# A change to a kernel

A Trainium2 kernel in raw Bass. Each change is traced through the code before it is run; then its result is given, and at the end why.

## The inputs

From the reference program:

~~~python
D_MODEL = 1024
BATCH = 1
SEQ = 1024
DEPTH = 1
DEC_BATCH = 8
DEC_SEQ = 4
PAST_LEN = 8192
PAGE_SIZE = 128
D_A = D_MODEL // 2
H_A = 4
DK = D_A // H_A
DV = D_A // H_A
D_B = D_MODEL - D_A
POOL_WINDOWS = (2, 4, 8, 16)
POOL_GROUP = D_B // len(POOL_WINDOWS)
POOL_HIST = max(POOL_WINDOWS) - 1
D_MIX = D_A + D_B
D_IN = 4 * D_A + D_B
CHUNK = 64
N_EXPERTS = 32
TOP_K = 4
D_FF = 1024
SWIGLU_LIMIT = 7.0
SWIGLU_ALPHA = 1.702
EPS = 1e-6
kernel_name = "hymba_hgrn2_pool_moe_adaln_step"
_drawn_inputs = setup_inputs
def setup_inputs(seed: int = 0) -> dict:
    key = jax.random.key(seed)
    ks = jax.random.split(key, 24)
    f32 = jnp.float32
    nrm = lambda k, shp, s: jax.random.normal(k, shp, f32) * s
    return {
        "x_prompt": nrm(ks[0], (BATCH, SEQ, D_MODEL), 1.0),
        "x_sample": nrm(ks[1], (DEC_BATCH, DEC_SEQ, D_MODEL), 1.0),
        "state_hgrn": nrm(ks[2], (DEPTH, DEC_BATCH, H_A, DK, DV), 0.5),
        "state_pool": nrm(ks[3], (DEPTH, DEC_BATCH, POOL_HIST, D_B), 1.0),
        "c_prompt": nrm(ks[4], (BATCH, D_MODEL), 1.0),
        "c_sample": nrm(ks[5], (DEC_BATCH, D_MODEL), 1.0),
        "w_ada": nrm(ks[6], (DEPTH, D_MODEL, 6 * D_MODEL), 0.5 * D_MODEL ** -0.5),
        "b_ada": nrm(ks[7], (DEPTH, 6 * D_MODEL), 0.02),
        "norm1": 1.0 + nrm(ks[8], (DEPTH, D_MODEL), 0.02),
        "norm2": 1.0 + nrm(ks[9], (DEPTH, D_MODEL), 0.02),
        "w_in": nrm(ks[10], (DEPTH, D_MODEL, D_IN), D_MODEL ** -0.5),
        "lower_bounds": nrm(ks[11], (DEPTH + 1, D_A), 0.5),
        "hgrn_norm": 1.0 + nrm(ks[12], (DEPTH, H_A, DV), 0.02),
        "w_pool": nrm(ks[13], (DEPTH, len(POOL_WINDOWS), POOL_GROUP, POOL_GROUP), POOL_GROUP ** -0.5),
        "pool_scale": 1.0 + nrm(ks[14], (DEPTH, D_B), 0.1),
        "w_out": nrm(ks[15], (DEPTH, D_MIX, D_MODEL), D_MIX ** -0.5),
        "w_router": nrm(ks[16], (DEPTH, D_MODEL, N_EXPERTS), D_MODEL ** -0.5),
        "b_router": nrm(ks[17], (DEPTH, N_EXPERTS), 0.01),
        "w_gu": nrm(ks[18], (DEPTH, N_EXPERTS, D_MODEL, 2 * D_FF), D_MODEL ** -0.5),
        "b_gu": nrm(ks[19], (DEPTH, N_EXPERTS, 2 * D_FF), 0.02),
        "w_down": nrm(ks[20], (DEPTH, N_EXPERTS, D_FF, D_MODEL), D_FF ** -0.5),
        "b_down": nrm(ks[21], (DEPTH, N_EXPERTS, D_MODEL), 0.02),
        "final_norm": 1.0 + nrm(ks[22], (D_MODEL,), 0.02),
    }
def setup_inputs(seed=0):
    import zlib
    import numpy as np
    out = dict(_drawn_inputs(seed))
    spreads = {}
    factors = {'norm1': 3.156,
     'norm2': 3.0,
     'hgrn_norm': 5.531,
     'b_router': 20.056,
     'b_gu': 8.0,
     'b_down': 42.403,
     'final_norm': 7.897}
    for name, (base, spread) in spreads.items():
        noise = np.random.default_rng([zlib.crc32(name.encode()), seed]).standard_normal(out[name].shape)
        drawn = base * np.exp(spread * noise) if base else spread * noise
        out[name] = __import__('jax').numpy.asarray(drawn.astype(out[name].dtype))
    for name, factor in factors.items():
        out[name] = (out[name] * factor).astype(out[name].dtype)
    return out
~~~

## The kernel

This version passes the check below. Parts that the changes do not touch are left out, as marked.

~~~python
from contextlib import ExitStack
import concourse.bass as bass
from concourse import mybir
F32 = mybir.dt.float32
F32R = mybir.dt.float32r
I32 = mybir.dt.int32
U32 = mybir.dt.uint32
ALU = mybir.AluOpType
ACT = mybir.ActivationFunctionType
AX = mybir.AxisListType.X
P = 128
D = 1024
KT = D // P
H = 4
HW = H * P
# ... lines 16 to 28 left out
FF = 1024
FT = FF // P
# ... lines 31 to 33 left out
ITEM = P
TAILS = (32, 64)
TAIL = max(TAILS)
REGION = 12 * ITEM
SLOTS = E * REGION
# ... lines 39 to 41 left out
IDLE = 1 + len(TAILS)
# ... lines 43 to 56 left out
def mixing(nc, a, scratch, out, keep):
    s = Signals(nc, "mix")
    with ExitStack() as ctx:
# ... lines 60 to 97 left out
        S = sb("S", [P, HW])
# ... lines 99 to 119 left out
        im = {n: f[:, j * E:(j + 1) * E] for j, n in enumerate(("m", "t", "cum", "le", "lem", "hot"))}
# ... lines 121 to 141 left out
        T0, T1, L0, L1, X0, X1, X2, X3 = (ctx.enter_context(nc.psum_tensor(n, [P, 512], F32))
# ... lines 143 to 158 left out
        def _(sp):
# ... lines 160 to 189 left out
            def store(t):
# ... lines 191 to 195 left out
                sp.sem_inc(s["met"], 1)
# ... lines 197 to 250 left out
        def _(pe):
# ... lines 252 to 264 left out
            def transpose_h(t, T):
                for half, bank in enumerate((T0, T1)):
# ... lines 267 to 273 left out
            def columns(bank, first, m, T, name):
                if m == 0:
                    pe.wait_ge(s[f"w_in{first // HW}"], 16)
                for kt in range(KT):
                    last = pe.matmul(bank[:, m * T:(m + 1) * T], w_in[:, kt, first + m * P:first + (m + 1) * P],
# ... lines 279 to 281 left out
            def rows(bank, first, T, name):
                pe.wait_ge(s[f"w_in{first // HW}"], 16)
                for kt in range(KT):
                    last = pe.matmul(bank[0:T, :], hT[:, kt * T:(kt + 1) * T], w_in[:, kt, first:first + HW],
                                     start=(kt == 0), stop=(kt == KT - 1))
                last.then_inc(s[name], 1)
            def project_fq(m, T):
                bank, first, name = ((X0, HW, "f_mm"), (X1, 0, "q_mm"))[m // H]
                columns(bank, first, m % H, T, name)
# ... lines 291 to 366 left out
            def project_out(t, T):
# ... lines 368 to 370 left out
                for n, bank in enumerate((X0, X1)):
# ... lines 372 to 379 left out
            def route(t, T):
                for half, bank in enumerate((T0, T1)):
# ... lines 382 to 474 left out
        def _(act):
# ... lines 476 to 481 left out
            def norm(src, T, col, done, tag):
# ... lines 483 to 485 left out
                act.activation(rs[0:T, col:col + 1], ss[0:T, col:col + 1], ACT.Sqrt, scale=1.0 / D, bias=eps[0:T, :]).then_inc(s["root" + tag], 1)
# ... lines 487 to 535 left out
            def norm_o(t, T):
# ... lines 537 to 543 left out
                act.activation(rs[0:T, 2:2 + H], ss[0:T, 2:2 + H], ACT.Sqrt, scale=1.0 / P, bias=eps[0:T, :]).then_inc(s["rooto"], 1)
# ... lines 545 to 547 left out
            def soften(t, T):
                act.wait_ge(s["nmax"], t + 1)
                act.activation(sm[0:T, 1:5], top[0:T, 0:TOPK], ACT.Exp, bias=sm[0:T, 0:1], accum_out=sm[0:T, 5:6]).then_inc(s["etop"], 1)
# ... lines 551 to 645 left out
        def _(dve):
# ... lines 647 to 689 left out
            def levels(t, T, blocks):
                n, base = H * T, t * LV
                def take(i):
# ... lines 693 to 695 left out
                    dve.sem_inc(s["met"], 1)
# ... lines 697 to 700 left out
                for i, B in enumerate(blocks):
# ... lines 702 to 734 left out
            def residual(t, T):
                dve.wait_ge(s["xr_in"], t * 16 + 16)
                dve.wait_ge(s["h2_out"], t * 16 + 16)
                for j, bank in enumerate((X0, X1)):
# ... lines 739 to 757 left out
            def choose(t, T):
                done = t + 1
                dve.wait_ge(s["lg"], done)
                dve.sem_inc(s["met"], 1)
# ... lines 762 to 829 left out
            dve.sem_inc(s["h2_out"], 16)
            dve.sem_inc(s["slotc_free"], 1)
# ... lines 832 to 963 left out
        def _(pool):
# ... lines 965 to 967 left out
            def levels(t, T, blocks):
                n = H * T
                for i, B in enumerate(blocks):
# ... lines 971 to 974 left out
            def keys(t, T):
                pool.wait_ge(s["f"], t + 1)
                pool.sem_inc(s["met"], 1)
# ... lines 978 to 988 left out
            def windows(t, T, nb, src):
# ... lines 990 to 996 left out
                for g, w in enumerate(WINDOWS):
# ... lines 998 to 1005 left out
                    pool.sem_inc(s["met"], 1)
# ... lines 1007 to 1016 left out
            def carry(t):
                pool.wait_ge(s["pool_d"], t + 1)
                pool.sem_inc(s["met"], 1)
# ... lines 1020 to 1023 left out
            def list_slots(t, T):
                pool.wait_ge(s["slotc"], t + 1)
                pool.sem_inc(s["met"], 1)
# ... lines 1027 to 1029 left out
            def listed(t):
                pool.wait_ge(s["listed"], 64 * t + 64)
                pool.sem_inc(s["slotc_free"], 1)
# ... lines 1033 to 1100 left out
            for g, w in enumerate(WINDOWS):
# ... lines 1102 to 1105 left out
            pool.sem_inc(s["carried"], 1)
# ... lines 1107 to 1116 left out
                tile(t, P)
            tile(TILES - 1, NS)
            t, T, n = TILES, NS, H * NS
            levels(t, T, BLOCKS_S)
            decay_q(t, T)
            pool.wait_ge(s["pool_mm"], t)
            windows(t, T, NB, vxs)
            pool.wait_ge(s["g_mm"], t + 1)
            pool.memset(Qz, 0.0).then_inc(s["c0"], 1)
            pool.wait_ge(s["v"], t + 1)
            for j in range(NB):
                last = pool.tensor_scalar(Vz[:, j, :], v[0:NS, :], seqmask[:, j:j + 1], 0.0, ALU.mult, ALU.add)
            last.then_inc(s["Vz"], 1)
            pool.wait_ge(s["c0"], 8)
            pool.wait_ge(s["qb"], t + 1)
            for j in range(NB):
                last = pool.tensor_copy(Qz.rearrange("p (h b t) -> p h b t", h=H, b=NB)[:, :, j, j * TS:(j + 1) * TS],
                                        qb[:, 0:n].rearrange("p (h t) -> p h t", h=H)[:, :, j * TS:(j + 1) * TS])
            last.then_inc(s["Qz"], 1)
            list_slots(t - 1, P)
            listed(t - 1)
            list_slots(t, T)
            pool.wait_ge(s["listed"], 64 * (TILES + 1))
    s.clear()
def experts(nc, a, scratch, keep):
    s = Signals(nc, "moe")
    GU, GRAINS, RING = 2 * KT, 3 * KT, 8
    ORDER = [(kt, b) for kt in range(4) for b in range(2)] + [(kt, b) for b in range(2) for kt in range(4, KT)]
    TAILED = {6: (0, 1, 2), 11: (3, 4, 5, 6, 7)}
    FREED = [max(ORDER.index((kt, 1)), *(q for q, kts in TAILED.items() if kt in kts)) + 1 for kt in range(KT)]
    DN = KT // 2
    with ExitStack() as ctx:
        def sb(name, shape, dt=F32):
            return ctx.enter_context(nc.sbuf_tensor(name, shape, dt))
        def ps(name):
            return ctx.enter_context(nc.psum_tensor(name, [P, 512], F32))
        raw = [sb(f"raw{c}", [P, 2, 1024]) for c in range(KT + DN)]
        hi = [sb(f"hi{j}", [P, 2, 512], F32R) for j in range(RING)]
        lo = [sb(f"lo{j}", [P, 2, 512], F32R) for j in range(RING)]
        table = sb("table", [1, (ITEMS + 2) * 3], I32)
        identm = keep["ident"]
        bgu = sb("bgu", [P, 2 * FF], F32R)
        eye = sb("eye", [P, E])
        sel = sb("sel", [P, P], F32R)
        idx = sb("idx", [P, 3], I32)
        spark = sb("spark", [1, 2])
        nxt = sb("nxt", [P, 3], I32)
        now = sb("now", [P, 3], I32)
        idx_t = sb("idx_t", [P, 3], I32)
        nxt_t = sb("nxt_t", [P, 3], I32)
        idx_u = sb("idx_u", [P, 3], I32)
        nxt_u = sb("nxt_u", [P, 3], I32)
        now_u = sb("now_u", [P, 3], I32)
        now_t = sb("now_t", [P, 3], I32)
        xg_t = sb("xg_t", [TAIL, D])
        xs_t = sb("xs_t", [P, KT * TAIL])
        xg = sb("xg", [P, D])
        xs = sb("xs", [P, KT, 2, P], F32R)
        sig, pair = sb("sigm", [P, 512]), sb("pair", [P, FF])
        gate, up = pair[:, 0:512], pair[:, 512:1024]
        act1 = sb("actm", [P, FF])
        aT = sb("aT", [P, FT, 2, P], F32R)
        y = act1
        act_t = act1[:, 512:1024]
        pg = [[ps(f"pg{u}{b}") for b in range(2)] for u in range(2)]
        py = [ps("py0"), ps("py1")]
        pt = [ps("pt0"), ps("pt1")]
        block = ctx.enter_context(nc.Block())
        gu_view = a["w_gu"][0].rearrange("e (k p) n -> e k p n", p=P)
        dn_view = a["w_down"][0].rearrange("e (k p) n -> e p k n", p=P)
        def field(eng, i, c, top):
            return eng.value_load(table[0:1, bass.ds(i * 3 + c, 1)], min_val=0, max_val=top)
        def rounds(eng, body):
            with eng.Fori(0, ITEMS // BLOCK) as block:
                with eng.If(field(eng, block * BLOCK, 0, IDLE) < IDLE):
                    with eng.Fori(block * (BLOCK // GROUP), block * (BLOCK // GROUP) + BLOCK // GROUP) as group:
                        with eng.If(field(eng, group * GROUP, 0, IDLE) < IDLE):
                            with eng.Fori(group * GROUP, group * GROUP + GROUP) as i:
                                cls = field(eng, i, 0, IDLE)
                                with eng.If(cls < IDLE):
# ... lines 1197 to 1204 stand in the diff
                    with eng.If(cls < 2):
                        body(i, TAILS[0])
                    with eng.Else():
                        body(i, TAILS[1])
            rounds(eng, choose)
        def chunk(q):
            return ORDER[q][0] if q < GU else KT + (q - GU) // 2
        def part(T, u):
            return slice(None) if T == TAILS[0] else u
        def per_group(T):
            return T * FF // P
        def aT_t(T):
            return xs_t[:, 0:KT * T].rearrange("p (c t) -> p c t", t=P)
        def grain(q):
            if q < GU:
                return raw[chunk(q)][:, :, ORDER[q][1] * 512:(ORDER[q][1] + 1) * 512]
            return raw[chunk(q)][:, q % 2, :].rearrange("p (u n) -> p u n", u=2)
        def wait_used(eng, i, q):
            if q < GRAINS - 1:
                eng.wait_ge(s["used"], i * (GRAINS - 1) + q + 1)
            else:
                eng.wait_ge(s["y_mm1"], i + 1)
        @block.sync
        def _(sp):
            sp.dma_start(table[:, :], scratch["table"].rearrange("i c -> (i c)").unsqueeze(0)).then_inc(s["table"], 16)
            for half in range(2):
                sp.dma_start(raw[KT + DN - 1][half * E:(half + 1) * E, :, :].rearrange("e u n -> e (u n)"), a["b_gu"][0]).then_inc(s["b_in"], 16)
            sp.wait_ge(s["table"], 16)
            def load(e, c):
                if c < KT:
                    dst, src = raw[c][:, :, :].rearrange("p u n -> p (u n)"), gu_view[bass.ds(e, 1), c].rearrange("o p n -> (o p) n")
                else:
                    dst, src = raw[c][:, :, :], dn_view[bass.ds(e, 1), :, 2 * (c - KT):2 * (c - KT) + 2, :].rearrange("o p k n -> (o p) k n")
                sp.dma_start(dst, src).then_inc(s[f"raw{c}"], 16)
            e0 = field(sp, 0, 1, E - 1)
            for c in range(KT + DN):
                if c == KT + DN - 1:
                    sp.wait_ge(s["bgu"], 1)
                load(e0, c)
            def reload(i, e_next, c):
                if c < KT:
                    wait_used(sp, i, FREED[c] - 1)
                else:
                    wait_used(sp, i, GU + 2 * (c - KT) + 1)
                load(e_next, c)
            def item(i):
                e_next = field(sp, i + 1, 1, E - 1)
                for c in range(RING // 2):
                    reload(i, e_next, c)
                with sp.If(field(sp, i + 1, 0, IDLE) < IDLE):
                    for c in range(RING // 2, KT + DN):
                        reload(i, e_next, c)
            each_item(sp, item)
        @block.gpsimd
        def _(pool):
            pool.wait_ge(s["table"], 16)
            def load_slots(item):
                first = field(pool, item, 2, SLOTS - ITEM - TAIL)
                pool.dma_start(idx[:, :], scratch["slots"][bass.ds(first, P), :]).then_inc(s["idx"], 16)
                for T, rows in zip(TAILS, (idx_t, idx_u)):
                    for g in range(P // T):
                        pool.dma_start(rows[g * T:(g + 1) * T, :], scratch["slots"][bass.ds(first + P, T), :]).then_inc(s["idx"], 16)
            def gather(item):
                pool.wait_ge(s["idx"], item * 112 + 112)
# ... lines 1269 to 1274 stand in the diff
                pool.wait_ge(s["xg"], item * 16 + 16)
                pool.wait_ge(s["xg_t"], item * 16 + 16)
                pool.sem_inc(s["met"], 1)
                pool.tensor_copy(nxt[:, :], idx[:, :])
                pool.tensor_copy(nxt_t[:, :], idx_t[:, :])
                pool.tensor_copy(nxt_u[:, :], idx_u[:, :]).then_inc(s["nxt"], 1)
                pool.wait_ge(s["nxt"], item + 1)
# ... lines 1282 to 1292 stand in the diff
                pool.tensor_copy(now[:, :], nxt[:, :])
# ... lines 1294 to 1299 stand in the diff
                    pool.sem_inc(s["met"], 1)
                    pool.indirect_dma_start(scratch["acc"][:, :], bass.IndirectOffsetOnAxis(ap=now_u[0:tail, 1:2], axis=0),
                                            pair[0:tail, :], None, compute_op=ALU.add).then_inc(s["y_out"], 16)
                pool.wait_ge(s["y0"], i + 2)
                pool.wait_ge(s["y1"], i + 2)
                pool.sem_inc(s["met"], 1)
                pool.indirect_dma_start(scratch["acc"][:, :], bass.IndirectOffsetOnAxis(ap=now[:, 1:2], axis=0),
                                        y[:, :], None, compute_op=ALU.add).then_inc(s["y_out"], 16 if tail else 32)
                with pool.If(field(pool, i + 1, 0, IDLE) == IDLE):
                    pool.wait_ge(s["y_out"], i * 32 + 64)
                    pool.wait_ge(s["idx"], i * 112 + 336)
                    pool.sem_inc(s["met"], 1)
            per_class(pool, item)
        @block.tensor
        def _(pe):
            def transpose_rows(item, half):
                if half == 0:
                    pe.wait_ge(s["xg"], item * 16 + 16)
                else:
                    pe.wait_ge(s["xlo"], item * 2 + 1)
                for c in range(4):
                    last = pe.transpose(pt[1][:, c * P:(c + 1) * P], xg[:, (half * 4 + c) * P:(half * 4 + c + 1) * P], identm[:, :])
                last.then_inc(s["x_ps"], 1)
            def transpose_act(i, b):
                pe.wait_ge(s["act"], i * 2 + b + 1)
                for c in range(4):
                    last = pe.transpose(pt[0][:, c * P:(c + 1) * P], act1[:, (b * 4 + c) * P:(b * 4 + c + 1) * P], identm[:, :])
                last.then_inc(s["aT_ps"], 1)
            def down_hi(kt, n):
                q = GU + kt
                pe.matmul(py[n][:, :], aT[:, kt, 0, :], hi[q % RING][:, n, :], start=(kt == 0), stop=False)
                pe.matmul(py[n][:, :], aT[:, kt, 0, :], lo[q % RING][:, n, :], start=False, stop=False)
            def down_lo(kt, n):
                return pe.matmul(py[n][:, :], aT[:, kt, 1, :], hi[(GU + kt) % RING][:, n, :], start=False, stop=(kt == KT - 1))
            def tail_rows(i, T):
                pe.wait_ge(s["xg_t"], i * 16 + 16)
                pe.sem_inc(s["met"], 1)
                for kt in range(KT):
                    last = pe.transpose(pt[0][:, kt * T:(kt + 1) * T], xg_t[0:T, kt * P:(kt + 1) * P], identm[0:T, 0:T])
                last.then_inc(s["xt_ps"], 1)
            def tail_bias(T):
                W = per_group(T)
                for u in range(W // 256):
                    for g in range(P // T):
                        pe.matmul(py[u][g * T:(g + 1) * T, :], sel[:, 0:T].bitcast(F32),
                                  bgu[:, :].rearrange("e (u n) -> e u n", u=2)[:, part(T, u), g * W:(g + 1) * W].bitcast(F32), start=True, stop=False)
            def tail_up(kt, T):
                W = per_group(T)
                for u in range(W // 256):
                    for g in range(P // T):
                        last = pe.matmul(py[u][g * T:(g + 1) * T, :], xs_t[:, kt * T:(kt + 1) * T], raw[kt][:, part(T, u), g * W:(g + 1) * W],
                                         start=False, stop=(kt == KT - 1))
                return last
            def tail_act(i, T):
                pe.wait_ge(s["act_t"], i + 1)
                for c in range(per_group(T) // P):
                    last = pe.transpose(pg[0][0][:, c * P:(c + 1) * P], act_t[:, c * P:(c + 1) * P], identm[:, :])
                last.then_inc(s["aTt_ps"], 1)
            def tail_down(kt, T):
                W = per_group(T)
                g, c = kt // (W // P), kt % (W // P)
                for n in range(P // T):
# ... lines 1362 to 1385 stand in the diff
                        pe.wait_ge(s["y1"], i + 1)
                        pe.sem_inc(s["met"], 1)
                        tail_bias(tail)
                    if tail:
                        for k in TAILED.get(q, ()):
# ... lines 1391 to 1402 stand in the diff
                transpose_rows(i + 1, 0)
# ... lines 1404 to 1433 stand in the diff
                        down_hi(kt, n)
                        last = down_lo(kt, n)
                        if n and kt == KT - 2:
                            last.then_inc(s["used"], 1)
                    last.then_inc(s[f"y_mm{n}"], 1)
            pe.wait_ge(s["table"], 16)
# ... lines 1440 to 1446 stand in the diff
                act.wait_ge(s[f"raw{chunk(q % GRAINS)}"], (i + q // GRAINS) * 16 + 16)
                if q >= RING:
                    wait_used(act, i, q - RING)
                act.activation(hi[q % RING][:, :, :], grain(q % GRAINS), ACT.Copy).then_inc(s["hi"], 1)
            def rows_hi(item, half):
                act.wait_ge(s["x_ps"], item * 2 + half + 1)
                act.activation(xs[:, half * 4:half * 4 + 4, 0, :], pt[1][:, :].rearrange("p (k t) -> p k t", k=4), ACT.Copy).then_inc(s["xhi"], 1)
            def squash(i, b):
                act.wait_ge(s["gate"], i * 2 + b + 1)
                act.activation(sig[:, :], gate[:, :], ACT.Sigmoid, scale=ALPHA).then_inc(s["sig"], 1)
            def act_cols(i, b):
                act.wait_ge(s["aT_ps"], i * 2 + b + 1)
                act.activation(aT[:, b * 4:b * 4 + 4, 0, :], pt[0][:, :].rearrange("p (k t) -> p k t", k=4), ACT.Copy).then_inc(s["aT"], 1)
            def item(i, tail):
                act.activation(spark[:, 1:2], spark[:, 0:1], ACT.Sigmoid)
                if tail:
                    act.wait_ge(s["xt_ps"], i + 1)
                    act.activation(xs_t[:, 0:KT * tail], pt[0][:, 0:KT * tail], ACT.Copy).then_inc(s["xt"], 1)
                for q in range(RING, GU + 3):
                    split_hi(i, q)
                if not tail:
                    for name in ("xt", "sig_t", "aT_t", "y_t"):
                        act.sem_inc(s[name], 1)
                if tail:
                    act.wait_ge(s["gate_t"], i + 1)
                    act.activation(sig[:, 0:per_group(tail)], gate[:, 0:per_group(tail)], ACT.Sigmoid, scale=ALPHA).then_inc(s["sig_t"], 1)
                squash(i, 0)
                for q in range(GU + 3, GU + 5):
                    split_hi(i, q)
                act_cols(i, 0)
                if tail:
                    act.wait_ge(s["aTt_ps"], i + 1)
                    act.activation(aT_t(tail), pg[0][0][:, 0:per_group(tail)].rearrange("p (c t) -> p c t", t=P), ACT.Copy).then_inc(s["aT_t"], 1)
                squash(i, 1)
                rows_hi(i + 1, 0)
                split_hi(i, GU + 5)
                split_hi(i, GU + 6)
                act_cols(i, 1)
                rows_hi(i + 1, 1)
                split_hi(i, GU + 7)
                if tail:
                    act.wait_ge(s["yt_mm"], i + 1)
                    T, W = tail, per_group(tail)
                    for n in range(P // T):
                        last = act.activation(pair[0:T, n * W:(n + 1) * W], pg[1][0][n * T:(n + 1) * T, 0:W], ACT.Copy)
                    last.then_inc(s["y_t"], 1)
                for q in range(RING):
                    split_hi(i, GRAINS + q)
                act.wait_ge(s["y_mm0"], i + 1)
                act.wait_ge(s["y_out"], i * 32 + 32)
                act.activation(y[:, 0:512], py[0][:, :], ACT.Copy).then_inc(s["y0"], 1)
                act.wait_ge(s["y_mm1"], i + 1)
                act.activation(y[:, 512:1024], py[1][:, :], ACT.Copy).then_inc(s["y1"], 1)
            act.wait_ge(s["spark"], 1)
            act.sem_inc(s["y0"], 1)
            act.sem_inc(s["y_t"], 1)
            act.wait_ge(s["b_in"], 32)
            act.wait_ge(s["b_zero"], 1)
            act.activation(bgu[:, :], raw[KT + DN - 1][:, :, :].rearrange("e u n -> e (u n)"), ACT.Copy).then_inc(s["bgu_hi"], 1)
            act.wait_ge(s["table"], 16)
            for half in range(2):
                rows_hi(0, half)
            for q in range(RING):
                split_hi(0, q)
            per_class(act, item)
        @block.vector
        def _(dve):
            def split_lo(i, q):
                dve.wait_ge(s["hi"], i * GRAINS + q + 1)
                dve.tensor_tensor(lo[q % RING][:, :, :], grain(q % GRAINS), hi[q % RING][:, :, :].bitcast(F32), ALU.subtract).then_inc(s["lo"], 1)
            def rows_lo(item, half):
                dve.wait_ge(s["xhi"], item * 2 + half + 1)
                dve.tensor_tensor(xs[:, half * 4:half * 4 + 4, 1, :], pt[1][:, :].rearrange("p (k t) -> p k t", k=4),
                                  xs[:, half * 4:half * 4 + 4, 0, :].bitcast(F32), ALU.subtract).then_inc(s["xlo"], 1)
            def swiglu(i, b, tail):
                wait_used(dve, i, (GU - 4 if b == 0 else GU) - 1)
                if b:
                    dve.wait_ge(s["act"], i * 2 + 1)
                else:
                    dve.wait_ge(s["act_t"], i + 1)
                    dve.wait_ge(s["y_out"], i * 32 + 32)
                dve.tensor_scalar(gate[:, :], pg[0][b][:, :], LIMIT, None, ALU.min).then_inc(s["gate"], 1)
                dve.tensor_scalar(up[:, :], pg[1][b][:, :], -LIMIT, LIMIT, ALU.max, ALU.min).then_inc(s["up"], 1)
# ... lines 1530 to 1534 left out
                dve.wait_ge(s["up"], i * 2 + b + 3)
                if tail and b:
                    dve.wait_ge(s["aTt_ps"], i + 1)
                dve.scalar_tensor_tensor(out=act1[:, b * 512:(b + 1) * 512], in0=up[:, :], scalar=1.0, in1=gate[:, :],
                                         op0=ALU.add, op1=ALU.mult).then_inc(s["act"], 1)
            def swiglu_tail(i, T):
# ... lines 1541 to 1544 left out
                dve.wait_ge(s["gt_mm"], i + 1)
                dve.wait_ge(s["y_out"], i * 32 + 32)
                dve.tensor_scalar(gate[:, 0:W], gate_ps, LIMIT, None, ALU.min).then_inc(s["gate_t"], 1)
                dve.tensor_scalar(up[:, 0:W], up_ps, -LIMIT, LIMIT, ALU.max, ALU.min).then_inc(s["up_t"], 1)
# ... lines 1549 to 1554 left out
                dve.scalar_tensor_tensor(out=act_t[:, 0:W], in0=up[:, 0:W], scalar=1.0, in1=gate[:, 0:W],
                                         op0=ALU.add, op1=ALU.mult).then_inc(s["act_t"], 1)
            def act_lo(i, b):
                dve.wait_ge(s["aT"], i * 2 + b + 1)
                dve.tensor_tensor(aT[:, b * 4:b * 4 + 4, 1, :], pt[0][:, :].rearrange("p (k t) -> p k t", k=4),
                                  aT[:, b * 4:b * 4 + 4, 0, :].bitcast(F32), ALU.subtract).then_inc(s["alo"], 1)
            def select(item):
                e = field(dve, item, 1, E - 1)
                dve.tensor_copy(sel[:, :].unsqueeze(1), eye[:, bass.ds(e, 1)].unsqueeze(2).broadcast_to([P, 1, P])).then_inc(s["sel"], 1)
            def item(i, tail):
                for q in range(RING, GU + 3):
                    split_lo(i, q)
                if tail:
                    swiglu_tail(i, tail)
                else:
                    for name in ("gate_t", "up_t", "glu_t", "act_t"):
                        dve.sem_inc(s[name], 1)
                swiglu(i, 0, tail)
                for q in range(GU + 3, GU + 5):
                    split_lo(i, q)
                act_lo(i, 0)
                swiglu(i, 1, tail)
                rows_lo(i + 1, 0)
                split_lo(i, GU + 5)
                split_lo(i, GU + 6)
# ... lines 1580 to 1582 left out
                split_lo(i, GU + 7)
                for q in range(RING):
                    split_lo(i, GRAINS + q)
            dve.memset(spark[:, 0:1], 0.0).then_inc(s["spark"], 1)
            dve.sem_inc(s["y1"], 1)
            dve.sem_inc(s["up"], 2)
            dve.memset(raw[KT + DN - 1][2 * E:P, :, :], 0.0).then_inc(s["b_zero"], 1)
# ... lines 1590 to 1595 left out
            dve.tensor_tensor(bgu[E:2 * E, :], raw[KT + DN - 1][E:2 * E, :, :].rearrange("e u n -> e (u n)"), bgu[E:2 * E, :].bitcast(F32), ALU.subtract).then_inc(s["bgu"], 1)
# ... lines 1597 to 1600 left out
            for q in range(RING):
                split_lo(0, q)
            per_class(dve, item)
    s.clear()
def combination(nc, a, scratch, out, keep):
    s = Signals(nc, "cmb")
    with ExitStack() as ctx:
# ... lines 1608 to 1631 left out
        def _(pe):
# ... lines 1633 to 1637 left out
            for t, T in tiles:
# ... lines 1639 to 1643 left out
                last.then_inc(s["bias"], 1)
        @block.scalar
        def _(act):
# ... lines 1647 to 1656 left out
            for t, T in tiles:
# ... lines 1658 to 1660 left out
                act.activation(r[0:T, t:t + 1], ss[0:T, t:t + 1], ACT.Sqrt, scale=1.0 / D, bias=eps[0:T, :]).then_inc(s["root"], 1)
# ... lines 1662 to 1670 left out
        def _(dve):
            def gather(t, T):
                dve.wait_ge(s["bias"], t + 1)
# ... lines 1674 to 1737 left out
~~~

## The check

Each version is built for the chip and then run in the instruction-level simulator with its race detector on. The run must end, and the outputs must be finite and agree with the reference within bounds. A version can fail by a data race, a semaphore race, a deadlock, NaN or inf, wrong values, a read of memory that it has not written, or a refusal by the build. The simulator fills memory that was never written with NaN and refuses most reads of bytes that still belong to an earlier tile. The race detector takes semaphore waits and drains, with what follows from them, as order. Queue order serves between TensorE's matmuls and transposes, except in the row-tile case below; on another engine it does not order a compute instruction's write after an earlier compute instruction's read, whatever the distance. It also counts as data races, when nothing orders them, two engines on one PSUM bank and 32-partition quadrant, reads included; two matmuls from different row tiles of one tiling mode into one bank and quadrant; and two Pool instructions in which different Q7 cores both read or both write the same 16 partitions, the cores being counted from each operand's start partition. A wait on an engine's compute instruction covers its earlier compute instructions. Most reads of SBUF or PSUM bytes last written under another tensor's name are refused, padding included.

## Change 1, to the kernel above

~~~diff
--- before.py
+++ after.py
@@ -1197,8 +1197,14 @@
                                     body(i, cls)
         def each_item(eng, body):
             rounds(eng, lambda i, cls: body(i))
-        def per_class(eng, body):
+        def per_class(eng, body, head=None, foot=None):
             def choose(i, cls):
+                if head:
+                    head(i)
+                split(i, cls)
+                if foot:
+                    foot(i)
+            def split(i, cls):
                 with eng.If(cls < 1):
                     body(i, 0)
                 with eng.Else():
@@ -1269,6 +1275,7 @@
                 pool.sem_inc(s["met"], 1)
                 pool.indirect_dma_start(xg[:, :], None, scratch["h2"][:, :],
                                         bass.IndirectOffsetOnAxis(ap=idx[:, 0:1], axis=0)).then_inc(s["xg"], 16)
+            def gather_tail():
                 pool.indirect_dma_start(xg_t[:, :], None, scratch["h2"][:, :],
                                         bass.IndirectOffsetOnAxis(ap=idx_u[0:TAIL, 0:1], axis=0)).then_inc(s["xg_t"], 16)
             def rotate(item):
@@ -1282,11 +1289,11 @@
                 load_slots(item + 1)
             load_slots(0)
             gather(0)
+            gather_tail()
             pool.dma_start(now[:, :], scratch["slots"][0:P, :]).then_inc(s["y_out"], 32)
             rotate(0)
             def item(i, tail):
                 pool.wait_ge(s["x_ps"], i * 2 + 2)
-                pool.wait_ge(s["xt_ps"], i + 1)
                 gather(i + 1)
                 pool.wait_ge(s["y_out"], i * 32 + 32)
                 pool.sem_inc(s["met"], 1)
@@ -1294,6 +1301,9 @@
                 pool.tensor_copy(now_t[:, :], nxt_t[:, :])
                 pool.tensor_copy(now_u[:, :], nxt_u[:, :]).then_inc(s["now"], 1)
                 pool.wait_ge(s["now"], i + 1)
+                pool.wait_ge(s["xt_ps"], i + 1)
+                pool.sem_inc(s["met"], 1)
+                gather_tail()
                 rotate(i + 1)
                 if tail:
                     pool.wait_ge(s["y_t"], i + 2)
@@ -1362,24 +1372,54 @@
                     last = pe.matmul(pg[1][0][n * T:(n + 1) * T, 0:W], aT_t(T)[:, c, g * T:(g + 1) * T],
                                      raw[KT + kt // 2][:, kt % 2, n * W:(n + 1) * W], start=(kt == 0), stop=(kt == KT - 1))
                 return last
+            def down_tail(i, first, T):
+                for c in range(2):
+                    pe.wait_ge(s[f"raw{KT + first // 2 + c}"], i * 16 + 16)
+                for k in range(4):
+                    last = tail_down(first + k, T)
+                return last
+            HEAD, FOOT = 4, 4
+            def bias(i, b):
+                if b == 0:
+                    pe.wait_ge(s["sel"], i + 1)
+                    pe.wait_ge(s["xlo"], i * 2 + 2)
+                    pe.wait_ge(s["y_t"], i + 1)
+                pe.wait_ge(s["up"], i * 2 + 1 + b)
+                for u in range(2):
+                    pe.matmul(pg[u][b][:, :], sel[:, :], bgu[:, u * FF + b * 512:u * FF + (b + 1) * 512], start=True, stop=False)
+            def up_grain(i, q):
+                kt, b = ORDER[q]
+                pe.wait_ge(s["lo"], i * GRAINS + q + 1)
+                wh, wl = hi[q % RING], lo[q % RING]
+                for u in range(2):
+                    pe.matmul(pg[u][b][:, :], xs[:, kt, 0, :], wh[:, u, :], start=False, stop=False)
+                    pe.matmul(pg[u][b][:, :], xs[:, kt, 0, :], wl[:, u, :], start=False, stop=False)
+                for u in range(2):
+                    last = pe.matmul(pg[u][b][:, :], xs[:, kt, 1, :], wh[:, u, :], start=False, stop=(kt == KT - 1))
+                last.then_inc(s["used"], 1)
+            def down_grain(i, kt):
+                pe.wait_ge(s["lo"], i * GRAINS + GU + kt + 1)
+                for n in range(2):
+                    down_hi(kt, n)
+                if kt % 4 == 0:
+                    pe.wait_ge(s["alo"], i * 2 + kt // 4 + 1)
+                for n in range(2):
+                    last = down_lo(kt, n)
+                last.then_inc(s["used"], 1)
+            def head(i):
+                for q in range(HEAD):
+                    if q < 2:
+                        bias(i, q)
+                    up_grain(i, q)
             def item(i, tail):
                 if tail:
                     tail_rows(i, tail)
-                for q, (kt, b) in enumerate(ORDER):
-                    if kt == 0:
-                        if b == 0:
-                            pe.wait_ge(s["sel"], i + 1)
-                            pe.wait_ge(s["xlo"], i * 2 + 2)
-                        pe.wait_ge(s["up"], i * 2 + 1 + b)
-                        if b == 0:
-                            pe.wait_ge(s["y_t"], i + 1)
-                            if not tail:
-                                for name in ("xt_ps", "gt_mm", "aTt_ps", "yt_mm"):
-                                    pe.sem_inc(s[name], 1)
-                        for u in range(2):
-                            pe.matmul(pg[u][b][:, :], sel[:, :], bgu[:, u * FF + b * 512:u * FF + (b + 1) * 512], start=True, stop=False)
-                    pe.wait_ge(s["lo"], i * GRAINS + q + 1)
-                    wh, wl = hi[q % RING], lo[q % RING]
+                else:
+                    for name in ("xt_ps", "gt_mm", "aTt_ps", "yt_mm"):
+                        pe.sem_inc(s[name], 1)
+                for q in range(HEAD, GU):
+                    if tail and q in TAILED:
+                        pe.wait_ge(s["lo"], i * GRAINS + q + 1)
                     if tail and q == min(TAILED):
                         pe.wait_ge(s["xt"], i + 1)
                         pe.wait_ge(s["y0"], i + 1)
@@ -1391,12 +1431,7 @@
                             last = tail_up(k, tail)
                         if q == GU - 5:
                             last.then_inc(s["gt_mm"], 1)
-                    for u in range(2):
-                        pe.matmul(pg[u][b][:, :], xs[:, kt, 0, :], wh[:, u, :], start=False, stop=False)
-                        pe.matmul(pg[u][b][:, :], xs[:, kt, 0, :], wl[:, u, :], start=False, stop=False)
-                    for u in range(2):
-                        last = pe.matmul(pg[u][b][:, :], xs[:, kt, 1, :], wh[:, u, :], start=False, stop=(kt == KT - 1))
-                    last.then_inc(s["used"], 1)
+                    up_grain(i, q)
                 transpose_act(i, 0)
                 if tail:
                     tail_act(i, tail)
@@ -1404,30 +1439,21 @@
                 pe.wait_ge(s["aT"], i * 2 + 1)
                 pe.wait_ge(s["y0"], i + 1)
                 pe.wait_ge(s["y1"], i + 1)
-                for kt in range(KT - 2):
+                for kt in range(FOOT):
                     if kt == 2:
                         transpose_act(i, 1)
                     if kt == 3:
                         transpose_rows(i + 1, 1)
-                    if kt == 4:
-                        pe.wait_ge(s["aT"], i * 2 + 2)
-                    if tail and kt % 4 == 0:
-                        if kt == 0:
-                            pe.wait_ge(s["aT_t"], i + 1)
-                        for c in range(2):
-                            pe.wait_ge(s[f"raw{KT + kt // 2 + c}"], i * 16 + 16)
-                        for k in range(4):
-                            last = tail_down(kt + k, tail)
-                        if kt:
-                            last.then_inc(s["yt_mm"], 1)
-                    pe.wait_ge(s["lo"], i * GRAINS + GU + kt + 1)
-                    for n in range(2):
-                        down_hi(kt, n)
-                    if kt % 4 == 0:
-                        pe.wait_ge(s["alo"], i * 2 + kt // 4 + 1)
-                    for n in range(2):
-                        last = down_lo(kt, n)
-                    last.then_inc(s["used"], 1)
+                    if tail and kt == 0:
+                        pe.wait_ge(s["aT_t"], i + 1)
+                        down_tail(i, 0, tail)
+                    down_grain(i, kt)
+                pe.wait_ge(s["aT"], i * 2 + 2)
+                if tail:
+                    down_tail(i, FOOT, tail).then_inc(s["yt_mm"], 1)
+            def foot(i):
+                for kt in range(FOOT, KT - 2):
+                    down_grain(i, kt)
                 pe.wait_ge(s["lo"], i * GRAINS + GRAINS)
                 for n in range(2):
                     for kt in (KT - 2, KT - 1):
@@ -1440,7 +1466,7 @@
             for half in range(2):
                 transpose_rows(0, half)
             pe.wait_ge(s["bgu"], 1)
-            per_class(pe, item)
+            per_class(pe, item, head, foot)
         @block.scalar
         def _(act):
             def split_hi(i, q):
~~~

### Trace

1. Hunks in order.
- `per_class` gains `head`/`foot`, called on either side of the class branch with the same `i`.
- Pool `gather` is split: `xg` stays in it, `xg_t` goes to `gather_tail()`, which reads `idx_u`.
- Pool prologue calls `gather_tail()` after `gather(0)`. In `item`, the `xt_ps` wait moves below the `now` copies and is followed by `met` and `gather_tail()`.
- PE: `bias`, `up_grain`, `down_grain`, `down_tail`, `head` (grains 0 to 3) and `foot` (down grains 4 to 7) are factored out. `tail_rows` (bank `pt0`) and the four stand-in `sem_inc`s now follow `head`. A `lo` wait is kept for q in `TAILED`.
- The down loop runs to `FOOT` = 4, then `down_tail(i, 4)` with `yt_mm`, then `foot`. No tensor is added.

2. Is the grain sequence unchanged? `ORDER` is (0,0),(0,1),(1,0),(1,1),(2,0),(2,1),(3,0),(3,1), then kt 4..7 with b=0, then kt 4..7 with b=1. `head` does bias 0, q0, bias 1, q1, q2, q3. The item loop does q = 4..15. Every (kt,b) occurs once, and `start=True` comes only from the bias, before its bank's first grain. `stop` falls at q=11 for b=0 and q=15 for b=1. `used` gains 16 here, then 4 in the item, 2 in `foot`, and 1 from the `n and kt == KT - 2` line: 23 = `GRAINS - 1`. The counts in `wait_used` hold.

3. May `bias(i, 0)` overwrite `pg[0][0]` and `pg[1][0]`? `up` starts at 2, so at i=0 the waits 1 and 2 pass. At i=5 they need 11 and 12, meaning the clamps of `swiglu(4,0)` and `swiglu(4,1)`, which read the `pg` banks, are done. The tail also uses these banks: `tail_act` writes `pg[0][0]` and `tail_down` writes `pg[1][0]`, both read by ACT. `y_t` starts at 1, and `y_t >= i + 1` requires item i-1's last ACT copy from `pg[1][0]`, or its stand-in. A wait on a compute instruction covers that engine's earlier compute instructions, so the `aT_t` copy is covered too. This wait is in `bias(i, 0)`, before the first matmul. `sel` and `xlo >= 2i+2` stand there as well and order `xs` and `sel`. Closed.

4. Can the `sem_inc`s on `xt_ps`, `gt_mm`, `aTt_ps`, `yt_mm` overtake a matmul's increment? On PE a sequencer instruction does not wait for earlier engine instructions to complete; the Trainium skill's PSUM page says this of an increment on a trailing nop. Suppose item 4 has a tail and item 5 has none. The `sem_inc`s of item 5 follow `head(5)`, whose `y_t >= 6` is met by ACT's `y_t` in item 4. ACT had by then waited for `xt_ps >= 5`, `gate_t >= 5` (issued by DVE after `gt_mm >= 5`), `aTt_ps >= 5` and `yt_mm >= 5`. All four counters are settled before PE adds to them. The converse, a no-tail item before a tail one, puts a sequencer increment ahead in program order of the transpose's. Closed.

5. Does running `tail_rows` after `head` break `pt0`? Its previous readers are ACT `act_cols(i-1,1)` and DVE `act_lo(i-1,1)`. PE waits `alo >= 2(i-1)+2` in `down_grain(i-1, 4)`, now in `foot(i-1)`, which precedes `tail_rows(i)`; `alo` follows `aT`. The next writer of `pt0` is `transpose_act(i, 0)`, after the `xt` wait at q=6. Since `min(TAILED)` = 6 lies in 4..15, that wait is still reached. The transposes use only `pt0`, so the open groups in the `pg` banks keep their written bits. Row tiles all start at partition 0.

6. `xs_t`: ACT writes it after `xt_ps >= i+1`. Its earlier readers, `tail_up` and `tail_down` of item i-1, precede that transpose on PE, so its completion covers them. The new `xs_t` is read only after the `xt` wait.

7. Does moving the `lo` wait expose `tail_up`, which reads `raw[k]` directly? At q=6 the kept wait needs `lo >= 24i+7`. That comes from DVE after `hi`, after ACT waited for the chunks of grains up to q=6, namely 0..3; `tail_up` reads 0, 1, 2. At q=11 the wait `24i+12` covers chunks up to 7, and `tail_up` reads 3..7. For release, `FREED[0]` = max(1, 6)+1 = 7, and the seventh `used` comes from grain 6, issued after that `tail_up`. `FREED[3]` = max(7, 11)+1 = 12 likewise. Both close.

8. Down path. For `first` = 0, `down_tail` waits `raw8` and `raw9`; for 4, `raw10` and `raw11`. These match `tail_down`'s `KT + kt // 2` for kt 0..3 and 4..7. `aT_t` is waited before the first call. `aT >= 2i+2` is waited before the second call, also when there is no tail, so `foot`'s reads of `aT` are ordered. `alo >= 2i+2` comes at kt=4 through `kt % 4 == 0`, before `down_lo`. The second tail block still precedes down grain 4. `sp` reloads `raw10` only after grain 21 (kt 5), and `raw11` after `y_mm1`. `py` needs `y0` and `y1 >= i+1`, still waited in the item before down grain 0. Closed.

9. Pool buffers, with i=0, i=5 and the last item. `gather_tail()` in item i fetches for i+1. It overwrites `xg_t`, whose readers are the transposes of `tail_rows(i)`; the wait `xt_ps >= i+1` covers them, at i=5 with 6. In a no-tail item the stand-in gives the count and nothing read `xg_t`; the preceding DMA write was confirmed by `rotate(i)` with `xg_t >= 16i+16`. `idx_u` was confirmed inside `gather(i+1)` by `idx >= 112(i+1)+112`. It is overwritten by `load_slots(i+2)` only after `rotate(i+1)` waits `xg_t >= 16(i+1)+16`. `gather(i+1)` no longer waits for `xt_ps`, but it touches only `xg`, read by the transposes behind `x_ps >= 2i+2`.

10. At i=0 the prologue issues both gathers before `rotate(0)`, which waits 16 on each. At the last item, `rotate(i+1)` drains both gathers and the final `If` waits for `y_out` and `idx >= 112i+336`, three loads past 112i. No DMA is left at `s.clear()`.

11. `now` and `nxt`: the `now*` copies follow `y_out >= 32i+32`, so the old scatters have read them. `now >= i+1` is waited before `rotate` rewrites `nxt*`. The inserted gather writes neither.

12. Deadlock? In a tail item ACT first waits for `xt_ps >= i+1`, before `split_hi(i, 8)`. PE must pass `head(i)` first, which needs `lo` up to 24i+4. Those grains were split in item i-1's final loop or the prologue, which supply 24i+1..24i+8. Had `head` needed a grain above 7, a cycle would arise; it stops at 3. Its other waits, `xlo`, `up` and `y_t`, come from item i-1. `sel` for i+1 falls in omitted DVE lines, but the wait needs the same count as before and does not depend on PE reaching `tail_rows`.

13. `tail_rows(i)` needs `xg_t >= 16i+16`, from Pool's item i-1, which needs `xt_ps >= i` (PE item i-1) and `y_out >= 32(i-1)+32`, from scatters of item i-2. PE's `transpose_rows(i+1, 0)` needs only `gather(i+1)`, issued before the new waits. Pool's wait for `xt_ps >= i+1` is met after `head(i)`, which waits on nothing Pool issues later. No cycle.

14. Build matters: `head` and `foot` take the loop value `i`, and `cls` is live across `head`. Shapes, dtypes and operands equal the former ones. Register use by the builder cannot be counted from the printed lines.

15. No fault was found. The riskiest new access is `gather_tail()` overwriting `xg_t` from its later place, closed by `pool.wait_ge(s["xt_ps"], i + 1)`. Next is the group of stand-in increments, closed by `y_t` in `bias(i, 0)`. The forecast is a pass, with slight doubt over register handling around the hoisted blocks.

Verdict before the run: it passes the check (chance of passing: 90 in 100).

### Result

The version passed the check. It also gave the right result on a Trainium2 chip.

## Why change 1 passed

A near version failed with a data race:

~~~text
RaceCondition: Single-core race (core 0)
READ(raw7) without proper synchronization with prior op WRITE(raw7) that updates moe_raw7 to 32, but this READ only waited on moe_raw7 >= 16 since its last clear or decrement (12 increments before that are not counted). The prior op is SDMA packets on HWDGE queue of SP (qSPDynamicHW) engines 0,1,2,3,4,5,6,7,8,9,10,11,12,13,14,15 (#150 on engine 0).
[cut]
~~~

From that version to this one:

~~~diff
--- before.py
+++ after.py
@@ -1419,4 +1419,6 @@
                         pe.sem_inc(s[name], 1)
                 for q in range(HEAD, GU):
+                    if tail and q in TAILED:
+                        pe.wait_ge(s["lo"], i * GRAINS + q + 1)
                     if tail and q == min(TAILED):
                         pe.wait_ge(s["xt"], i + 1)
~~~

The easiest break is the tail's direct read of `raw`. `tail_up` reads `raw[k]` with no `raw` wait of its own. It is ordered after the load by `lo`: DVE's `split_lo` waits for `hi`, and ACT's `split_hi` waits for the chunk's `raw` semaphore.

The factoring puts each grain's `lo` wait inside `up_grain`, which is called after the tail block. At q = 11, `TAILED` sends k = 3 to 7 through `tail_up`. Grain 10 is (6, 0), so without a further wait PE has only `lo >= 24i + 11`, which covers chunks 0 to 6. `raw7` is first split as grain 11. The version keeps `if tail and q in TAILED: pe.wait_ge(s["lo"], i * GRAINS + q + 1)` before the block, giving 24i + 12.

The near version lacks exactly these lines. Its message has a read of `raw7` that waited on `moe_raw7 >= 16` while the write brings it to 32. That is the load for item 1, and the reader is likely `tail_up(7, T)`; the message does not name it. The rule that a count short of a DMA's full increment does not show its data landed comes from the message and from the Trainium skill's DMA page.

At q = 6 the block reads chunks 0 to 2, already covered by grain 5, so only q = 11 depends on the kept wait.

The trace in hindsight. The forecast was right. Step 7 decided it: it asked about the moved `lo` wait and found that `24i+12` covers chunks up to 7 while `tail_up` reads 3..7. It did not work out that at q = 6 the wait adds nothing, and step 15 ranked `gather_tail()` as the riskiest access, where the near version's run points to `raw7`. Step 12 rested partly on left-out DVE lines, for `sel` and also for the later `xlo`, whose `rows_lo(i + 1, 1)` is not printed. Step 14 left register use open; the passing result settles that, along with the deadlock question of steps 12 and 13 for the tested inputs. The chip run gave the right result too.

To carry over. When a per-step wait is moved into a helper, check every access that stays between the wait's old place and the helper's call: here a direct read of `raw[k]` needed the `lo` count of the current grain, and the previous grain's count fell one chunk short.
